# A change to a kernel

A Trainium2 kernel in Tile for eight cores. Each change is traced through the code before it is run; then its result is given, and at the end why.

## The inputs

From the reference program:

~~~python
D_MODEL = 1024
BATCH = 1
SEQ = 2048
DEPTH = 1
HEAD_DIM = 64
W_A = D_MODEL // 4
W_B = D_MODEL // 2
W_C = D_MODEL // 4
NH_A = W_A // HEAD_DIM
NH_B = W_B // HEAD_DIM
NG_C = 4
G_C = W_C // NG_C
N_HEADS_TOTAL = NH_A + NH_B + W_C // HEAD_DIM
MIX_WIDTH = W_A + W_B + W_C
IN_COLS = 2 * W_A + 3 * W_B + W_C
CHUNK = 128
SB_BLOCK = 128
POOL_WINDOWS = (2, 4, 8, 16)
D_FF = ((8 * D_MODEL // 3) + 127) // 128 * 128
CONV_WIDTH = 3
EPS = 1e-6
kernel_name = "hybrid_sgu_stickbreak_pool_convffn"
_drawn_inputs = setup_float32
def setup_float32(seed: int = 0) -> dict:
    key = jax.random.key(0)
    ks = jax.random.split(key, 16)
    f32 = jnp.float32
    def nrm(k, shape, scale):
        return jax.random.normal(k, shape, f32) * scale
    return {
        "x": nrm(ks[0], (BATCH, SEQ, D_MODEL), 1.0),
        "norm1_g": 1.0 + nrm(ks[1], (DEPTH, D_MODEL), 0.05),
        "w_in": nrm(ks[2], (DEPTH, D_MODEL, IN_COLS), D_MODEL ** -0.5),
        "sgu_norm_g": 1.0 + nrm(ks[3], (DEPTH, W_A), 0.05),
        "sgu_w": nrm(ks[4], (DEPTH, NH_A, CHUNK, CHUNK), 0.05),
        "sgu_b": 1.0 + nrm(ks[5], (DEPTH, NH_A, CHUNK), 0.05),
        "pool_w": nrm(ks[6], (DEPTH, NG_C, G_C, G_C), G_C ** -0.5),
        "pool_scale": 1.0 + nrm(ks[7], (DEPTH, W_C), 0.05),
        "mix_norm_g": 1.0 + nrm(ks[8], (DEPTH, MIX_WIDTH), 0.05),
        "w_o": nrm(ks[9], (DEPTH, MIX_WIDTH, D_MODEL), MIX_WIDTH ** -0.5),
        "norm2_g": 1.0 + nrm(ks[10], (DEPTH, D_MODEL), 0.05),
        "w_up": nrm(ks[11], (DEPTH, D_MODEL, 2 * D_FF), D_MODEL ** -0.5),
        "conv_w": nrm(ks[12], (DEPTH, CONV_WIDTH, 2 * D_FF), CONV_WIDTH ** -0.5),
        "conv_b": nrm(ks[13], (DEPTH, 2 * D_FF), 0.01),
        "w_down": nrm(ks[14], (DEPTH, D_FF, D_MODEL), D_FF ** -0.5),
        "final_g": 1.0 + nrm(ks[15], (D_MODEL,), 0.05),
    }
def setup_float32(seed=0):
    import zlib
    import numpy as np
    out = dict(_drawn_inputs(seed))
    spreads = {}
    factors = {'sgu_norm_g': 8.0, 'sgu_b': 7.794, 'pool_scale': 3.039, 'conv_b': 8.0}
    for name, (base, spread) in spreads.items():
        noise = np.random.default_rng([zlib.crc32(name.encode()), seed]).standard_normal(out[name].shape)
        drawn = base * np.exp(spread * noise) if base else spread * noise
        out[name] = __import__('jax').numpy.asarray(drawn.astype(out[name].dtype))
    for name, factor in factors.items():
        out[name] = (out[name] * factor).astype(out[name].dtype)
    return out
def setup_inputs():
    return {k: jnp.asarray(v).astype(jnp.bfloat16) for k, v in setup_float32(0).items()}
~~~

## The kernel

This version passes the check below.

~~~python
from concourse import mybir, bass
F32 = mybir.dt.float32
BF16 = mybir.dt.bfloat16
AF = mybir.ActivationFunctionType
ALU = mybir.AluOpType
AX = mybir.AxisListType
P = 128
GROUPS = [list(range(8))]
EPS = 1e-6
NF = 22
def input_shard_spec():
    return {}
def _after(tc, later, earlier, why):
    tc.add_manual_dep(
        later.ins,
        earlier.ins.name,
        mybir.DependencyInfo(mybir.DependencyClass.NoSync, mybir.DependencyReason.DATA),
        reason=why,
    )
def kernel(tc, ins, outs):
    nc = tc.nc
    mm = nc.tensor.matmul
    out = outs[0]
    x = ins["x"]
    pid_sp = nc.sync.partition_id()
    pid_v = nc.vector.partition_id()
    from contextlib import ExitStack
    with ExitStack() as es:
        const = es.enter_context(tc.sbuf_pool(name="const", bufs=1))
        wts = es.enter_context(tc.sbuf_pool(name="wts", bufs=1))
        act = es.enter_context(tc.sbuf_pool(name="act", bufs=1))
        small = es.enter_context(tc.sbuf_pool(name="small", bufs=1))
        work = es.enter_context(tc.sbuf_pool(name="work", bufs=2))
        pmm = es.enter_context(tc.psum_pool(name="pmm", bufs=2))
        attn_psum = ExitStack()
        psz = attn_psum.enter_context(tc.psum_pool(name="psz", bufs=2))
        pav = attn_psum.enter_context(tc.psum_pool(name="pav", bufs=2))
        reg = es.enter_context(tc.sbuf_pool(name="reg", bufs=1))
        es.enter_context(tc.manual_schedule(engines={mybir.EngineType.PE}))
        class Region:
            def __init__(self, at, end):
                self.at, self.end = at, end
            def tile(self, shape, dtype, name):
                n = 4 if dtype == F32 else 2
                for d in shape[1:]:
                    n *= d
                t = reg.tile(shape, dtype, name=name, offset=self.at)
                self.at += -(-n // 32) * 32
                assert self.at <= self.end, name
                return t
        SP_BYTES, ALL_BYTES, WO_BYTES = 34816, 34816 + 40960, 34816 + 40960 + 16384
        REG_BYTES = WO_BYTES + 16384
        win = Region(SP_BYTES, ALL_BYTES)
        early = Region(9216, SP_BYTES)
        def _sync(later, earlier):
            tc.add_manual_dep(
                later.ins,
                earlier.ins.name,
                mybir.DependencyInfo(mybir.DependencyClass.Sync, mybir.DependencyReason.DATA),
                reason="bulk loads keep out of the way of the exchanges",
            )
        front = ExitStack()
        front.enter_context(tc.manual_schedule(engines={mybir.EngineType.DVE, mybir.EngineType.Activation}))
        xb = [act.tile([P, 1024], BF16, name=f"x{b}") for b in range(2)]
        w_in = ins["w_in"]
        stage = Region(ALL_BYTES, WO_BYTES).tile([P, 8, 1024], BF16, name="stage")
        w_qk = win.tile([P, 8, 8, 128], BF16, name="w_qk")
        w_v = win.tile([P, 8, 512], BF16, name="w_v")
        w_a = win.tile([P, 8, 512], BF16, name="w_a")
        win.at = SP_BYTES + 34816
        w_p = win.tile([P, 8, 256], BF16, name="w_p")
        wi = w_in[0].rearrange("(k p) c -> p k c", p=P)
        send = [early.tile([P, 8, 192], BF16, name=f"send{b}") for b in range(2)]
        early.at = SP_BYTES - 5632
        hT_all = act.tile([P, 2, 8, P], BF16, name="hT", tag="hT")
        hT = [hT_all[:, b, :, :] for b in range(2)]
        rowsg = early.tile([P, P], BF16, name="rowsg")
        rows1 = early.tile([P, P], BF16, name="rows1")
        rows2 = early.tile([P, P], BF16, name="rows2")
        sguw = early.tile([P, 4, P], BF16, name="sguw")
        xh = early.tile([P, 1024], BF16, name="xh")
        hTh = act.tile([P, 8, P], BF16, name="hTh", tag="yT1")
        heat = Region(0, 9216).tile([P, 512], BF16, name="heat")
        nc.vector.memset(heat[:], 1.0)
        warm = pav.tile([P, 512], F32, name="warm", tag="av")
        def heating(n):
            for _ in range(n):
                mm(warm[:], heat[:, 0:128], heat[:], start=True, stop=True)
        heating(12)
        nc.vector.memset(rowsg[:], 0.0)
        nc.vector.memset(rows1[:], 0.0)
        nc.vector.memset(rows2[:], 0.0)
        nc.scalar.dma_start(out=rowsg[0:8, :], in_=ins["norm1_g"][0].rearrange("(k p) -> k p", p=P))
        def load_x(b):
            nc.sync.dma_start(out=xb[b][:], in_=x[0, bass.ds(pid_sp * 128 + 1024 * b, 128), :])
        load_x(0)
        for c in range(4):
            nc.sync.dma_start(out=stage[:, 2 * c:2 * c + 2, :], in_=wi[:, 2 * c:2 * c + 2, 512:1536])
            if c == 2:
                load_x(1)
        nc.gpsimd.memset(xh[:], 0.0)
        for c in range(2):
            nc.sync.dma_start(out=w_v[:, 4 * c:4 * c + 4, :], in_=wi[:, 4 * c:4 * c + 4, 1536:2048])
        for c in range(2):
            nc.sync.dma_start(out=w_a[:, 4 * c:4 * c + 4, :], in_=wi[:, 4 * c:4 * c + 4, 0:512])
        nc.sync.dma_start(out=xh[0:16, :], in_=x[0, bass.ds(((pid_sp + 15) & 15) * 128 + 112, 16), :])
        nc.sync.dma_start(out=xh[16:32, :], in_=x[0, bass.ds(pid_sp * 128 + 1008, 16), :])
        second = []
        def dma2(**kw):
            second.append(nc.sync.dma_start(**kw))
        cw = ins["conv_w"]
        dma2(out=rows1[8:16, :], in_=ins["norm2_g"][0].rearrange("(k p) -> k p", p=P))
        dma2(out=rows1[16:24, :], in_=ins["mix_norm_g"][0].rearrange("(k p) -> k p", p=P))
        dma2(out=rows1[24:28, :], in_=ins["sgu_b"][0])
        dma2(out=sguw[:], in_=ins["sgu_w"][0].rearrange("h t s -> t h s"))
        sgug = const.tile([P, 256], BF16, name="sgug")
        dma2(out=sgug[:], in_=ins["sgu_norm_g"][0].partition_broadcast(P))
        dma2(out=w_p[:], in_=wi[:, :, 2048:2304])
        pscale = const.tile([P, 256], BF16, name="pscale")
        dma2(out=pscale[:], in_=ins["pool_scale"][0].partition_broadcast(P))
        poolw = const.tile([P, 2, 64], BF16, name="poolw")
        for g in range(4):
            dma2(out=poolw[64 * (g % 2):64 * (g % 2) + 64, g // 2, :], in_=ins["pool_w"][0, g])
        dma2(out=rows1[28:72, :], in_=ins["conv_b"][0].rearrange("(k p) -> k p", p=P))
        dma2(out=rows1[72:116, :], in_=cw[0, 0].rearrange("(k p) -> k p", p=P))
        dma2(out=rows2[0:44, :], in_=cw[0, 1].rearrange("(k p) -> k p", p=P))
        dma2(out=rows2[44:88, :], in_=cw[0, 2].rearrange("(k p) -> k p", p=P))
        fing = const.tile([P, 1024], BF16, name="fing")
        dma2(out=fing[:], in_=ins["final_g"][:].partition_broadcast(P))
        wup_d = ins["w_up"][0].rearrange("(k p) c -> p k c", p=P)
        NG = 6
        w_up = []
        late = Region(SP_BYTES, ALL_BYTES)
        g2reg = Region(WO_BYTES, REG_BYTES)
        bulk = []
        def bulk_dma(out_, in_):
            d = nc.sync.dma_start(out=out_, in_=in_)
            if len(bulk) >= 2:
                _sync(d, bulk[-2])
            for g in gate:
                _sync(d, g)
            bulk.append(d)
        gate = []
        def hold(inst):
            gate[:] = [inst]
        def load_up(g):
            n = min(4, NF - 4 * g) * P
            pair = []
            for h in range(2):
                t = (wts if g < 2 else g2reg if g == 2 else late).tile([P, 8, n], BF16, name=f"wup{g}_{h}")
                for k in range(0, 8, 4):
                    bulk_dma(t[:, k:k + 4, :], wup_d[:, k:k + 4, 2816 * h + 512 * g:2816 * h + 512 * g + n])
                pair.append(t)
            w_up.append(pair)
        def select01(t, pattern, base, cm, op=ALU.is_ge, inv=0.0, src=1.0):
            nc.gpsimd.memset(t, src)
            nc.gpsimd.affine_select(out=t, in_=t, pattern=pattern, compare_op=op, fill=inv, base=base, channel_multiplier=cm)
        ident = const.tile([P, P], BF16, name="ident")
        select01(ident[:], [[1, P]], 0, -1, op=ALU.is_equal)
        shift = const.tile([P, P], BF16, name="shift")
        select01(shift[:], [[1, P]], -64, -1, op=ALU.is_equal)
        tri = const.tile([P, P], BF16, name="tri")
        select01(tri[:], [[-1, P]], 0, 1, src=-8.0)
        never = const.tile([P, P], BF16, name="never")
        select01(never[:], [[1, P]], 0, -1, op=ALU.is_gt, inv=-1e30, src=0.0)
        nhalf = const.tile([P, 8], F32, name="nhalf")
        nc.gpsimd.memset(nhalf[:], -0.5)
        idx8 = small.tile([P, 8], F32, name="idx8")
        nc.gpsimd.iota(idx8[:], pattern=[[1, 8]], base=0, channel_multiplier=0, allow_small_or_imprecise_dtypes=True)
        gv = const.tile([P, 8], F32, name="gv")
        tp = pmm.tile([P, P], BF16, name="tpv", tag="mm")
        nc.tensor.transpose(tp[:], rowsg[:], ident[:])
        nc.vector.tensor_copy(gv[:], tp[:, 0:8])
        g1 = gv[:]
        def rms_scale(src, name):
            scr = work.tile([P, 1024], BF16, name="scr", tag="scr", bufs=1)
            ss = small.tile([P, 1], F32, name=f"ss_{name}")
            nc.scalar.activation(scr[:], src, AF.Square, scale=1.0 / 32, accum_out=ss[:])
            ms = small.tile([P, 1], F32, name=f"ms_{name}")
            nc.vector.tensor_scalar(ms[:], ss[:], EPS, None, ALU.add)
            rs = small.tile([P, 1], F32, name=f"rs_{name}")
            nc.gpsimd.tensor_tensor(rs[:], ms[:], nhalf[:, 0:1], ALU.pow)
            return rs
        def transpose_scale(src, dst, g, n=P, parts=(0, 1)):
            for c in parts:
                tp = pmm.tile([P, 4, P], BF16, name="tp", tag="mm")
                for k in range(4):
                    nc.tensor.transpose(tp[:, k, :], src[:, 512 * c + P * k:512 * c + P * k + P], ident[:])
                last = nc.vector.tensor_tensor(dst[:, 4 * c:4 * c + 4, :], tp[:, :, 0:n], g[:, 4 * c:4 * c + 4].unsqueeze(2).to_broadcast([P, 4, n]), ALU.mult)
            return last
        nc.gpsimd.memset(hTh[:], 0.0)
        def scaled(src, name):
            rs = rms_scale(src[:], name)
            xn = work.tile([P, 1024], BF16, name="xn")
            nc.vector.tensor_scalar(xn[:], src[:], rs[:], None, ALU.mult)
            return xn
        recv_all = act.tile([P, 16, 192], BF16, name="recv_all", tag="recv_gT")
        recv = [recv_all[:, 8 * b:8 * b + 8, :] for b in range(2)]
        def arrange(copy, c, q):
            copy(w_qk[:, 2 * c:2 * c + 2, :, 64 * q:64 * q + 64], stage[:, 2 * c:2 * c + 2, 512 * q:512 * q + 512].rearrange("p k (h d) -> p k h d", d=64))
        def qk_part(b, k):
            if k == 0:
                qk_ps[b] = [pav.tile([P, 4, P], F32, name="psqk", tag="av") for _ in range(2)]
            for h in range(8):
                mm(qk_ps[b][h // 4][:, h % 4, :], w_qk[:, k, h, :], hT[b][:, k, :], start=(k == 0 and h % 4 == 0), stop=(k == 7), skip_group_check=True)
            if k == 7:
                nc.vector.tensor_copy(send[b][:, 0:4, 0:128], qk_ps[b][0][:])
                nc.scalar.copy(send[b][:, 4:8, 0:128], qk_ps[b][1][:])
        def v_part(b):
            v_mm(b, range(8))
            send_qkv(b)
        def v_mm(b, ks):
            if ks[0] == 0:
                v_ps[b] = pmm.tile([P, 512], F32, name="pv", tag="mm")
            for k in ks:
                mm(v_ps[b][:], hT[b][:, k, :], w_v[:, k, :], start=(k == 0), stop=(k == 7))
        def send_qkv(b):
            pv = v_ps[b]
            sent = nc.vector.tensor_copy(send[b][:, :, 128:192], pv[:].rearrange("p (h d) -> p h d", d=64))
            if b == 0:
                for d in second:
                    _sync(d, sent)
            with tc.collective(replica_groups=GROUPS, shared_outs=[recv[b]], sems=1, stream=f"qkv{b}") as cc:
                inc = cc.remote_dma_broadcast_einops(recv[b], send[b][:], remote_sem=cc.sems[0], rearrange="R P S F -> S P R F")
                cc.wait_inc(cc.sems[0], inc, acquire=[recv[b]])
        qk_ps, v_ps = [None, None], [None, None]
        xn0 = scaled(xb[0], "x0")
        heating(2)
        arrange(nc.scalar.copy, 0, 1)
        arrange(nc.vector.tensor_copy, 0, 0)
        normed = transpose_scale(xn0, hT[0], g1)
        arrange(nc.scalar.copy, 1, 1)
        arrange(nc.vector.tensor_copy, 1, 0)
        heating(4)
        for k in range(4):
            qk_part(0, k)
        arrange(nc.scalar.copy, 2, 1)
        arrange(nc.vector.tensor_copy, 2, 0)
        for k in range(4, 6):
            qk_part(0, k)
        xn1 = scaled(xb[1], "x1")
        arrange(nc.vector.tensor_copy, 3, 0)
        arrange(nc.vector.tensor_copy, 3, 1)
        transpose_scale(xn1, hT[1], g1)
        for k in range(6, 8):
            qk_part(0, k)
        breg = Region(WO_BYTES, REG_BYTES)
        ph = breg.tile([P, 256], BF16, name="ph")
        def halo_square():
            halo_rs.append(rms_scale(xh[:], "xh"))
        def halo_scale():
            xn = work.tile([P, 1024], BF16, name="xn")
            nc.vector.tensor_scalar(xn[:], xh[:], halo_rs[0][:], hmask[:], ALU.mult, ALU.mult)
            halo_rs.append(xn)
        def halo_t(c):
            transpose_scale(halo_rs[1], hTh[:, :, 0:32], g1, 32, (c,))
        halo_rs = []
        def halo_pool():
            php = pmm.tile([P, 256], F32, name="php", tag="mm")
            for k in range(8):
                mm(php[:], hTh[:, k, :], w_p[:, k, :], start=(k == 0), stop=(k == 7))
            nc.vector.tensor_copy(ph[:], php[:])
        gelus = []
        btiles = [
            {
                n: breg.tile(shape, dt, name=f"{n}{b}")
                for n, shape, dt in (
                    ("uv", [P, 512], F32), ("sqv", [P, 4, 64], F32), ("vg", [P, 256], BF16),
                    ("yac", [P, 8, 64], F32), ("pb", [P, 256], BF16), ("dT", [P, 2, P], BF16), ("yn", [P, 512], BF16),
                )
            }
            for b in range(2)
        ]
        rates = {}
        def head_rate(src, name):
            sq = work.tile([P, 8, 64], F32, name="sq", tag="scr", bufs=1)
            nc.scalar.activation(sq[:], src, AF.Square, scale=0.125)
            ss = small.tile([P, 8], F32, name=f"hs_{name}")
            nc.vector.tensor_reduce(ss[:], sq[:], AX.X, ALU.add)
            nc.vector.tensor_scalar(ss[:], ss[:], EPS, None, ALU.add)
            rates[name] = small.tile([P, 8], F32, name=f"hr_{name}")
            nc.gpsimd.tensor_tensor(rates[name][:], ss[:], nhalf[:], ALU.pow)
        def head_scale(src, dst, name):
            nc.vector.tensor_tensor(dst, src, rates[name][:].unsqueeze(2).to_broadcast([P, 8, 64]), ALU.mult)
        pas = [None, None]
        def gate_in(b, half):
            if half == 0:
                pas[b] = pmm.tile([P, 512], F32, name="pa", tag="mm")
            for k in range(4 * half, 4 * half + 4):
                mm(pas[b][:], hT[b][:, k, :], w_a[:, k, :], start=(k == 0), stop=(k == 7))
            if half == 1:
                nc.vector.tensor_copy(btiles[b]["uv"][:], pas[b][:])
        def gelu(b):
            uv = btiles[b]["uv"]
            gelus.append(nc.scalar.activation(uv[:], uv[:], AF.Gelu))
        def pool_in(b):
            pp = pmm.tile([P, 256], F32, name="pp", tag="mm")
            for k in range(8):
                mm(pp[:], hT[b][:, k, :], w_p[:, k, :], start=(k == 0), stop=(k == 7))
            nc.vector.tensor_copy(btiles[b]["pb"][:], pp[:])
        sgu_rs = []
        def sgu_square(b):
            uv, sq = btiles[b]["uv"], btiles[b]["sqv"]
            v4 = uv[:, 256:512].rearrange("p (h d) -> p h d", d=64)
            nc.vector.tensor_tensor(sq[:], v4, v4, ALU.mult)
            ss = small.tile([P, 4], F32, name=f"sgs{b}")
            nc.vector.tensor_reduce(ss[:], sq[:], AX.X, ALU.add)
            nc.vector.tensor_scalar(ss[:], ss[:], 1.0 / 64, EPS, ALU.mult, ALU.add)
            rs = small.tile([P, 4], F32, name=f"sgr{b}")
            nc.gpsimd.tensor_tensor(rs[:], ss[:], nhalf[:, 0:4], ALU.pow)
            sgu_rs.append(rs)
        def sgu_scale(b):
            uv, sq, vg = btiles[b]["uv"], btiles[b]["sqv"], btiles[b]["vg"]
            v4 = uv[:, 256:512].rearrange("p (h d) -> p h d", d=64)
            nc.vector.tensor_tensor(sq[:], v4, sgu_rs[b][:].unsqueeze(2).to_broadcast([P, 4, 64]), ALU.mult)
            nc.vector.tensor_tensor(vg[:], sq[:].rearrange("p h d -> p (h d)"), sgug[:], ALU.mult)
        def sgu_mix(b):
            bt = btiles[b]
            uv, vg, yac = bt["uv"], bt["vg"], bt["yac"]
            pss = pmm.tile([P, 4, 64], F32, name="pss", tag="mm")
            for h in range(4):
                mm(pss[:, h, :], wmT[:, h, :], vg[:, 64 * h:64 * h + 64], start=(h == 0), stop=True, skip_group_check=True)
            nc.vector.tensor_tensor(yac[:, 0:4, :], pss[:], sgub.unsqueeze(2).to_broadcast([P, 4, 64]), ALU.add)
            nc.vector.tensor_tensor(yac[:, 0:4, :], yac[:, 0:4, :], uv[:, 0:256].rearrange("p (h d) -> p h d", d=64), ALU.mult)
        def gate_rate(b):
            head_rate(btiles[b]["yac"][:], f"ac{b}")
        def gate_scale(b):
            head_scale(btiles[b]["yac"][:], btiles[b]["yn"][:].rearrange("p (h d) -> p h d", d=64), f"ac{b}")
        def sgu_out(b):
            yn = btiles[b]["yn"]
            tp = pmm.tile([P, 4, P], BF16, name="tpy", tag="mm")
            for k in range(4):
                nc.tensor.transpose(tp[:, k, :], yn[:, P * k:P * k + P], ident[:])
            for a in range(2):
                gsl = gm[:, 6 * a:6 * a + 2].unsqueeze(2).to_broadcast([P, 2, P])
                nc.vector.tensor_tensor(yT[b][:, 6 * a:6 * a + 2, :], tp[:, 2 * a:2 * a + 2, :], gsl, ALU.mult)
        def pool_mix(b):
            bt = btiles[b]
            pb, dT = bt["pb"], bt["dT"]
            for q in range(2):
                pd = pmm.tile([P, 2, P], F32, name="pd", tag="mm")
                mm(pd[:], pb[:, P * q:P * q + P], band[b][:, 2 * q:2 * q + 2, :], start=True, stop=False)
                mm(pd[:, :, 0:16], ph[:, P * q:P * q + P], hband[b][:, 2 * q:2 * q + 2, :], start=False, stop=True)
                nc.vector.tensor_copy(dT[0:64, q, :], pd[0:64, 0, :])
                nc.vector.tensor_copy(dT[64:128, q, :], pd[64:128, 1, :])
        def pool_out(b):
            dT, yac = btiles[b]["dT"], btiles[b]["yac"]
            pc = pmm.tile([P, 2, P], F32, name="pc", tag="mm")
            for q in range(2):
                mm(pc[:, q, :], dT[:, q, :], pw[:, q, :], start=(q == 0), stop=True, skip_group_check=True)
            nc.vector.tensor_copy(yac[:, 4:8, :], pc[:].rearrange("p q (h d) -> p (q h) d", d=64))
        spp = [Region(0, 9216), Region(9216, SP_BYTES)]
        q2 = [None, None]
        sp = {}
        barrier = []
        yb_recv = [act.tile([P, 8, 64], BF16, name=f"ybr{b}") for b in range(2)]
        def phase(insts_prev, inst):
            for p_ in insts_prev:
                _after(tc, inst, p_, "activation table order")
        shifted = []
        areg = Region(SP_BYTES, ALL_BYTES)
        acc = {}
        def attn_prep(b):
            t = act.tile([P, 1024], BF16, name=f"q2_{b}", tag=f"qx{b}")
            for c in range(2):
                ps = psz.tile([P, 512], F32, name="psq", tag="z") if b == 0 else pmm.tile([P, 512], F32, name="psq", tag="mm")
                shifted.append(mm(ps[:], shift[:], recv[b][:, 4 * c:4 * c + 4, 0:128], start=True, stop=True))
                copy = nc.vector.tensor_copy if c == 0 else nc.scalar.copy
                copy(t[:, 512 * c:512 * c + 512], ps[:])
            for i in range(8 * b + 7, 8 * b - 1, -1):
                lo = 128 * i - 1024 * b
                a = areg.tile([P, 1024 - lo], BF16, name=f"acc{i}")
                nc.sync.dma_start(out=a[64:128, :], in_=t[64:128, lo:1024])
                nc.gpsimd.memset(a[0:64, 0:128], 0.0)
                acc[b, i] = a[:]
            if b == 1:
                a = areg.tile([P, 8, 1024], BF16, name="accs")
                nc.sync.dma_start(out=a[64:128, :, :], in_=t[64:128, :].unsqueeze(1).to_broadcast([64, 8, 1024]))
                for i in range(8):
                    acc[b, i] = a[:, i, :]
            q2[b] = t
        def kmat(i):
            return recv[i // 8][:, i % 8, 0:128]
        def chunks(lo):
            return [(max(lo, 512 * c), 512 * c + 512) for c in range(2) if 512 * c + 512 > lo]
        def attn_soft(b, i):
            lo = max(0, 128 * i - 1024 * b)
            ps = psz.tile([P, 1024], F32, name="z1", tag="z")
            for a, e in chunks(lo):
                mm(ps[:, a:e], kmat(i), q2[b][:, a:e], start=True, stop=True, skip_group_check=True)
            if i >= 8 * b:
                mm(ps[:, lo:lo + 128], ident[:], never[:], start=False, stop=True, skip_group_check=True)
            t = spp[b].tile([P, 1024 - lo], BF16, name=f"sp{b}_{i}")
            last = nc.scalar.activation(t[:], ps[:, lo:1024], AF.Softplus, scale=0.125)
            sp[b, i] = t
            if i > 0:
                sums.append((b, i, t, 1024 - lo))
            phase(barrier, last)
            softs.append(last)
        def add_sums(b, i, t, w):
            fold = work.tile([64, 1024], BF16, name="fold", bufs=2)
            nxt = acc[b, i - 1][0:64, -w:]
            nc.gpsimd.tensor_copy(fold[:, 0:w], t[64:128, :])
            if i == 8 * b + 7:
                nc.vector.tensor_tensor(nxt, fold[:, 0:w], t[0:64, :], ALU.add)
            else:
                nc.vector.tensor_tensor(fold[:, 0:w], fold[:, 0:w], t[0:64, :], ALU.add)
                nc.vector.tensor_tensor(nxt, acc[b, i][0:64, :], fold[:, 0:w], ALU.add)
        softs, exps = [], []
        def scores(b, i):
            lo = max(0, 128 * i - 1024 * b)
            s = sp[b, i]
            ps = psz.tile([P, 1024], F32, name="z2", tag="z")
            for a, e in chunks(lo):
                mm(ps[:, a:e], kmat(i), acc[b, i][:, a - lo:e - lo], start=True, stop=False, skip_group_check=True)
            if i >= 8 * b:
                mm(ps[:, lo:lo + 128], ident[:], never[:], start=False, stop=False, skip_group_check=True)
            for a, e in chunks(lo):
                mm(ps[:, a:e], tri[:], s[:, a - lo:e - lo], start=False, stop=True, skip_group_check=True)
            att = work.tile([P, 1024], BF16, name="att", bufs=3)
            ex = nc.scalar.activation(att[:, lo:1024], ps[:, lo:1024], AF.Exp, scale=0.125)
            phase(barrier, ex)
            exps.append(ex)
            return att
        av = [None, None]
        def values(b, i, att):
            if i == 8 * b + 7:
                av[b] = pav.tile([P, 8, 64], F32, name="av", tag="av")
            lo = max(0, 128 * i - 1024 * b)
            for j in range(7, lo // 128 - 1, -1):
                mm(av[b][:, j, :], att[:, 128 * j:128 * j + 128], recv[i // 8][:, i % 8, 128:192], start=(i == 8 * b + 7 and j == 7), stop=(i == 0), skip_group_check=True)
        def send_y(b):
            ysend = work.tile([P, 8, 64], BF16, name="ybs", tag="th")
            head_scale(av[b][:], ysend[:], f"b{b}")
            with tc.collective(replica_groups=GROUPS, shared_outs=[yb_recv[b]], sems=1, stream=f"y{b}") as cc:
                inc = cc.remote_dma_broadcast_einops(yb_recv[b], ysend[:], remote_sem=cc.sems[0], rearrange="R P S F -> S P R F")
                cc.wait_inc(cc.sems[0], inc, acquire=[yb_recv[b]])
        x2 = [None, None]
        halo = [act.tile([P, 9, 16], BF16, name=f"halo{b}") for b in range(2)]
        nc.gpsimd.memset(halo[0][:, 0, :], 0.0)
        def mix_t(b):
            tp = pmm.tile([P, 4, P], BF16, name="tpb", tag="mm")
            yb = yb_recv[b].rearrange("p h d -> p (h d)")
            for k in range(4):
                arrived = nc.tensor.transpose(tp[:, k, :], yb[:, P * k:P * k + P], ident[:])
            nc.vector.tensor_tensor(yT[b][:, 2:6, :], tp[:], gm[:, 2:6].unsqueeze(2).to_broadcast([P, 4, P]), ALU.mult)
            x2[b] = act.tile([P, 1024], F32, name=f"x2_{b}", tag=f"qx{b}")
            hold(arrived)
        def mix_o(b, c):
            po = pmm.tile([P, 512], F32, name="po", tag="mm")
            order = (0, 1, 6, 7, 2, 3, 4, 5)
            for n, k in enumerate(order):
                mm(po[:], yT[b][:, k, :], w_o[:, k, 512 * c:512 * c + 512], start=(n == 0), stop=(n == 7))
            nc.vector.tensor_tensor(x2[b][:, 512 * c:512 * c + 512], po[:], xb[b][:, 512 * c:512 * c + 512], ALU.add)
        mixed = [None, None]
        def mix_rate(b):
            rates[f"m{b}"] = rms_scale(x2[b][:], f"m{b}")
        def mix_scale(b):
            mixed[b] = work.tile([P, 1024], BF16, name="xn")
            nc.vector.tensor_scalar(mixed[b][:], x2[b][:], rates[f"m{b}"][:], None, ALU.mult)
        def mix_norm(b):
            transpose_scale(mixed[b], h2T[b][:, :, 2:130], g2)
            hs = small.tile([P, 8, 2], BF16, name=f"hs{b}")
            nc.vector.tensor_copy(hs[:], h2T[b][:, :, 128:130])
            if b == 1:
                nc.vector.tensor_copy(halo[1][:, 0, :], halo[0][:, 8, :])
            dst = halo[b][:, 1:9, :]
            with tc.collective(replica_groups=GROUPS, shared_outs=[dst], sems=1, stream=f"halo{b}") as cc:
                inc = cc.remote_dma_broadcast_einops(dst, hs[:].rearrange("p k c -> p (k c)"), remote_sem=cc.sems[0], repeat="R p f -> S p R f")
                cc.wait_inc(cc.sems[0], inc, acquire=[dst])
            nc.vector.tensor_copy(h2T[b][:, :, 0:2], halo[b][:, bass.ds(pid_v, 1), :].rearrange("p o (k c) -> p (o k) c", c=2))
        gT = [None]
        ffn_last = [None]
        silus = []
        def ffn(g, halves):
            if gT[0] is None:
                gT[0] = act.tile([P, NF, 2, P], BF16, name="gT", tag="recv_gT")
            hs = slice(halves[0], halves[-1] + 1)
            nh = len(halves)
            for j0 in range(4 * g, min(4 * g + 4, NF), 2):
                zc = [work.tile([P, 2, 2, P], BF16, name=f"zc{h}") for h in range(2)]
                for j in (j0, j0 + 1):
                    jj = j - 4 * g
                    for h in range(2):
                        pu = pff.tile([P, 2, 130], F32, name="pu", tag="pu")
                        for k in range(8):
                            ffn_last[0] = mm(pu[:, 0:nh, :], w_up[g][h][:, k, P * jj:P * jj + P], h2T_all[:, hs, k, :], start=(k == 0), stop=(k == 7), skip_group_check=True)
                        w0, w1, w2, bb = conv_scalars(h, j)
                        t1 = work.tile([P, 2, P], F32, name="t1", bufs=3)[:, 0:nh]
                        nc.scalar.activation(t1, pu[:, 0:nh, 2:130], AF.Identity, scale=w2, bias=bb)
                        nc.vector.scalar_tensor_tensor(t1, pu[:, 0:nh, 1:129], w1, t1, ALU.mult, ALU.add)
                        nc.vector.scalar_tensor_tensor(zc[h][:, j - j0, 0:nh], pu[:, 0:nh, 0:128], w0, t1, ALU.mult, ALU.add)
                th = work.tile([P, 2, 2, P], BF16, name="th", tag="th")
                phase(exps, nc.scalar.activation(th[:, :, 0:nh], zc[0][:, :, 0:nh], AF.Silu))
                nc.vector.tensor_tensor(gT[0][:, j0:j0 + 2, hs], th[:, :, 0:nh], zc[1][:, :, 0:nh], ALU.mult)
        ereg = Region(SP_BYTES, ALL_BYTES)
        def down(b):
            every = ereg.tile([P, 8, 1024], BF16, name=f"every{b}")
            x3 = x2[b]
            for c in range(2):
                pd = pmm.tile([P, 512], F32, name="pdn", tag="mm")
                for j in range(NF):
                    mm(pd[:], gT[0][:, j, b, :], w_dn[min(j // 7, 2)][:, j - 7 * min(j // 7, 2), 512 * c:512 * c + 512], start=(j == 0), stop=(j == NF - 1))
                nc.vector.tensor_tensor(x3[:, 512 * c:512 * c + 512], pd[:], x2[b][:, 512 * c:512 * c + 512], ALU.add)
            rs = rms_scale(x3[:], f"f{b}")
            o = work.tile([P, 1024], BF16, name="o", tag="scr", bufs=1)
            nc.vector.scalar_tensor_tensor(o[:], x3[:], rs[:], fing[:], ALU.mult, ALU.mult)
            with tc.collective(replica_groups=GROUPS, shared_outs=[every[:]], sems=1, stream=f"out{b}") as cc:
                inc = cc.remote_dma_broadcast_einops(every[:], o[:], remote_sem=cc.sems[0], repeat="R p f -> S p R f")
                cc.wait_inc(cc.sems[0], inc, acquire=[every[:]])
            nc.sync.dma_start(out=out[0, 1024 * b:1024 * b + 1024, :].rearrange("(r p) f -> p r f", p=P), in_=every[:])
        pos = const.tile([P, 4, 16], F32, name="pos")
        setup = nc.gpsimd.iota(pos[:], pattern=[[0, 4], [1, 16]], base=1, channel_multiplier=0, allow_small_or_imprecise_dtypes=True)
        _after(tc, setup, normed, "activations first")
        pidf = const.tile([P, 1], F32, name="pidf")
        nc.vector.tensor_copy(pidf[:], idx8[:, bass.ds(pid_v, 1)])
        pid128 = small.tile([P, 1], F32, name="pid128")
        _after(tc, nc.vector.tensor_scalar(pid128[:], pidf[:], 128.0, None, ALU.mult), normed, "activations first")
        hmask = const.tile([P, 1], F32, name="hmask")
        hm = small.tile([P, 1], F32, name="hm")
        _after(tc, nc.gpsimd.memset(hm[:], 1.0), normed, "activations first")
        nc.gpsimd.affine_select(out=hm[:], in_=hm[:], pattern=[[0, 1]], compare_op=ALU.is_ge, fill=0.0, base=-16, channel_multiplier=1)
        nc.vector.tensor_tensor(hmask[:], hm[:], pidf[:], ALU.max)
        nc.vector.tensor_scalar(hmask[:], hmask[:], 1.0, None, ALU.min)
        band = [win.tile([P, 4, P], BF16, name=f"band{b}") for b in range(2)]
        hband = [breg.tile([P, 4, 16], BF16, name=f"hband{b}") for b in range(2)]
        b01 = early.tile([P, 4, P], BF16, name="b01")
        h01 = [early.tile([P, 4, 16], BF16, name=f"h01_{b}") for b in range(2)]
        invc = early.tile([P, 4, 16], F32, name="invc")
        tmpb = early.tile([P, 4, 16], F32, name="tmpb")
        WINDOWS = (2, 4, 8, 16)
        _after(tc, nc.gpsimd.memset(b01[:], 1.0), normed, "activations first")
        nc.gpsimd.affine_select(out=b01[:], in_=b01[:], pattern=[[0, 4], [1, P]], compare_op=ALU.is_ge, fill=0.0, base=0, channel_multiplier=-1)
        for b in range(2):
            select01(h01[b][:], [[0, 4], [0, 16]], 15 + 16 * b, -1)
        for g, w in enumerate(WINDOWS):
            nc.gpsimd.affine_select(out=b01[:, g, :], in_=b01[:, g, :], pattern=[[-1, P]], compare_op=ALU.is_ge, fill=0.0, base=w - 1, channel_multiplier=1)
            for b in range(2):
                nc.gpsimd.affine_select(out=h01[b][:, g, :], in_=h01[b][:, g, :], pattern=[[-1, 16]], compare_op=ALU.is_ge, fill=0.0, base=w - 17 - 16 * b, channel_multiplier=1)
            nc.vector.tensor_scalar(invc[:, g, :], pos[:, g, :], pid128[:], float(w), ALU.add, ALU.min)
        nc.vector.reciprocal(invc[:], invc[:])
        nc.vector.tensor_tensor(tmpb[:], b01[:, :, 0:16], invc[:], ALU.mult)
        def bands():
            for g, w in enumerate(WINDOWS):
                nc.vector.scalar_tensor_tensor(band[1][:, g, :], b01[:, g, :], 1.0 / w, ident[:], ALU.mult, ALU.subtract)
                nc.vector.tensor_scalar(hband[1][:, g, :], h01[1][:, g, :], 1.0 / w, None, ALU.mult)
            nc.vector.tensor_copy(band[0][:], band[1][:])
            nc.vector.tensor_tensor(band[0][:, :, 0:16], tmpb[:], ident[:, 0:16].unsqueeze(1).to_broadcast([P, 4, 16]), ALU.subtract)
            nc.vector.tensor_tensor(hband[0][:], h01[0][:], invc[:], ALU.mult)
        pw = const.tile([P, 2, P], BF16, name="pw")
        nc.gpsimd.memset(pw[:], 0.0)
        def pool_weights():
            for g in range(4):
                a, q = 64 * (g % 2), g // 2
                nc.vector.tensor_tensor(pw[a:a + 64, q, a:a + 64], poolw[a:a + 64, q, :], pscale[a:a + 64, 64 * g:64 * g + 64], ALU.mult)
        v_part(0)
        halo_square()
        table = small.tile([P, 1], F32, name="table")
        nc.scalar.activation(table[:], nhalf[:, 0:1], AF.Softplus)
        bands()
        halo_scale()
        for k in range(8):
            qk_part(1, k)
        attn_prep(0)
        sums = []
        def settle(n):
            while len(sums) > n:
                add_sums(*sums.pop(0))
        ahead = {
            6: [lambda: v_mm(1, range(0, 4))],
            5: [lambda: v_mm(1, range(4, 8)), lambda: send_qkv(1)],
            2: [pool_weights],
            1: [lambda: attn_prep(1)],
        }
        for i in range(7, -1, -1):
            attn_soft(0, i)
            for fn in ahead.get(i, ()):
                fn()
            settle(2)
        vec = const.tile([P, 256], F32, name="vec")
        wmT = const.tile([P, 4, P], BF16, name="wmT")
        def vectors():
            for i, r in enumerate((rows1, rows2)):
                tp = pmm.tile([P, P], BF16, name="tpv", tag="mm")
                nc.tensor.transpose(tp[:], r[:], ident[:])
                nc.vector.tensor_copy(vec[:, P * i:P * i + P], tp[:])
        def gates():
            tp = pmm.tile([P, 4, P], BF16, name="tpw", tag="mm")
            for h in range(4):
                nc.tensor.transpose(tp[:, h, :], sguw[:, h, :], ident[:])
            nc.vector.tensor_copy(wmT[:], tp[:])
            nc.gpsimd.affine_select(out=wmT[:], in_=wmT[:], pattern=[[0, 4], [1, P]], compare_op=ALU.is_ge, fill=0.0, base=0, channel_multiplier=-1)
        fill = {
            12: [lambda: floor(0)],
            11: [vectors],
            10: [gates],
            8: [lambda: floor(1)],
            7: [lambda: gate_in(0, 0)],
            6: [lambda: gate_in(0, 1)],
            5: [lambda: gate_in(1, 0)],
            4: [lambda: gate_in(1, 1)],
        }
        def floor(b):
            k = recv[b][0:64, :, 0:128]
            nc.vector.tensor_scalar(k, k, 0.0, -8.0, ALU.mult, ALU.add)
        for i in range(15, -1, -1):
            attn_soft(1, i)
            for fn in fill.get(i, ()):
                fn()
            settle(4)
        gelu(0)
        gelu(1)
        phase(softs, gelus[0])
        phase(softs, gelus[1])
        _after(tc, nc.scalar.activation(table[:], nhalf[:, 0:1], AF.Exp), gelus[1], "activation table order")
        pool_in(0)
        pool_in(1)
        halo_t(0)
        halo_t(1)
        g2, gm = vec[:, 8:16], vec[:, 16:24]
        sgub = vec[:, 24:28]
        def conv_scalars(h, j):
            f = 22 * h + j
            return vec[:, 72 + f:73 + f], vec[:, 128 + f:129 + f], vec[:, 172 + f:173 + f], vec[:, 28 + f:29 + f]
        barrier = list(gelus)
        hold(shifted[2])
        for g in range(2):
            load_up(g)
        w_o = Region(ALL_BYTES, WO_BYTES).tile([P, 8, 1024], BF16, name="w_o")
        for k in range(0, 8, 2):
            bulk_dma(w_o[:, k:k + 2, :], ins["w_o"][0].rearrange("(k p) c -> p k c", p=P)[:, k:k + 2, :])
        fill = {
            (0, 7): [halo_pool, lambda: settle(3)],
            (0, 6): [lambda: sgu_square(0), lambda: settle(2)],
            (0, 5): [lambda: pool_mix(0), lambda: sgu_square(1)],
            (0, 4): [lambda: pool_mix(1), lambda: settle(1)],
            (0, 3): [lambda: sgu_scale(0), lambda: settle(0)],
            (0, 2): [lambda: pool_out(0), lambda: sgu_scale(1)],
            (0, 1): [lambda: pool_out(1)],
            (1, 15): [lambda: head_rate(av[0][:], "b0")],
            (1, 14): [lambda: sgu_mix(0), lambda: sgu_mix(1)],
            (1, 13): [lambda: gate_rate(0)],
            (1, 12): [lambda: send_y(0), lambda: gate_rate(1)],
            (1, 11): [lambda: gate_scale(0)],
            (1, 10): [lambda: sgu_out(0), lambda: gate_scale(1)],
            (1, 9): [lambda: sgu_out(1)],
            (1, 7): [lambda: mix_t(0)],
            (1, 6): [lambda: mix_o(0, 0)],
            (1, 5): [lambda: mix_o(0, 1)],
            (1, 4): [lambda: mix_rate(0)],
            (1, 3): [lambda: mix_scale(0)],
            (1, 2): [lambda: mix_norm(0)],
        }
        yT = [act.tile([P, 8, P], BF16, name=f"yT{b}", tag=f"yT{b}") for b in range(2)]
        h2T_all = act.tile([P, 2, 8, 130], BF16, name="h2T", tag="hT")
        h2T = [h2T_all[:, b, :, :] for b in range(2)]
        behind = None
        for b in range(2):
            for i in range(8 * b + 7, -1, -1):
                att = scores(b, i)
                if behind:
                    values(*behind)
                for fn in fill.get((b, i), ()):
                    fn()
                behind = (b, i, att)
        values(*behind)
        head_rate(av[1][:], "b1")
        front.close()
        send_y(1)
        load_up(2)
        attn_psum.close()
        pff = es.enter_context(tc.psum_pool(name="pff", bufs=6, reuse_waits="tile"))
        ffn(0, (0,))
        ffn(1, (0,))
        mix_t(1)
        mix_o(1, 0)
        mix_o(1, 1)
        for g in range(3, NG):
            load_up(g)
        wdn_d = ins["w_down"][0].rearrange("(k p) c -> p k c", p=P)
        dreg = Region(0, SP_BYTES)
        w_dn = []
        for c in (0, 7):
            w_dn.append(dreg.tile([P, 7, 1024], BF16, name=f"wdn{c}"))
            for k in (0, 2, 4):
                n = 3 if k == 4 else 2
                bulk_dma(w_dn[-1][:, k:k + n, :], wdn_d[:, c + k:c + k + n, :])
        w_dn.append(Region(ALL_BYTES, WO_BYTES).tile([P, 8, 1024], BF16, name="wdn14"))
        for k in range(0, 8, 2):
            bulk_dma(w_dn[-1][:, k:k + 2, :], wdn_d[:, 14 + k:16 + k, :])
        mix_rate(1)
        mix_scale(1)
        ffn(2, (0,))
        mix_norm(1)
        for g in range(3):
            ffn(g, (1,))
        for g in range(3, NG):
            ffn(g, (0, 1))
        down(0)
        down(1)
~~~

## The check

Each version is built for the chip and then run in the instruction-level simulator with its race detector on. The run must end, and the outputs must be finite and agree with the reference within bounds. A version can fail by a data race, a semaphore race, a deadlock, NaN or inf, wrong values, a read of memory that it has not written, or a refusal by the build. The simulator fills memory that was never written with NaN and refuses most reads of bytes that still belong to an earlier tile. Tile gives a tile its slot at its first write; tiles of one tag take their slots in the order in which the code first writes them, while other ready work may be reordered; a deadlock over slots is found when the kernel is built. The race detector takes semaphore waits and drains, with what follows from them, as order. Queue order serves between TensorE's matmuls and transposes, except in the row-tile case below; on another engine it does not order a compute instruction's write after an earlier compute instruction's read, whatever the distance. It also counts as data races, when nothing orders them, two engines on one PSUM bank and 32-partition quadrant, reads included; two matmuls from different row tiles of one tiling mode into one bank and quadrant; and two Pool instructions in which different Q7 cores both read or both write the same 16 partitions, the cores being counted from each operand's start partition. A wait on an engine's compute instruction covers its earlier compute instructions. Most reads of SBUF or PSUM bytes last written under another tensor's name are refused, padding included.

## Change 1, to the kernel above

~~~diff
--- before.py
+++ after.py
@@ -203,9 +203,9 @@
                 qk_ps[b] = [pav.tile([P, 4, P], F32, name="psqk", tag="av") for _ in range(2)]
             for h in range(8):
                 mm(qk_ps[b][h // 4][:, h % 4, :], w_qk[:, k, h, :], hT[b][:, k, :], start=(k == 0 and h % 4 == 0), stop=(k == 7), skip_group_check=True)
-            if k == 7:
-                nc.vector.tensor_copy(send[b][:, 0:4, 0:128], qk_ps[b][0][:])
-                nc.scalar.copy(send[b][:, 4:8, 0:128], qk_ps[b][1][:])
+        def qk_out(b):
+            nc.vector.tensor_copy(send[b][:, 0:4, 0:128], qk_ps[b][0][:])
+            nc.scalar.copy(send[b][:, 4:8, 0:128], qk_ps[b][1][:])
         def v_part(b):
             v_mm(b, range(8))
             send_qkv(b)
@@ -244,6 +244,7 @@
         transpose_scale(xn1, hT[1], g1)
         for k in range(6, 8):
             qk_part(0, k)
+        qk_out(0)
         breg = Region(WO_BYTES, REG_BYTES)
         ph = breg.tile([P, 256], BF16, name="ph")
         def halo_square():
@@ -400,7 +401,8 @@
         def add_sums(b, i, t, w):
             fold = work.tile([64, 1024], BF16, name="fold", bufs=2)
             nxt = acc[b, i - 1][0:64, -w:]
-            nc.gpsimd.tensor_copy(fold[:, 0:w], t[64:128, :])
+            copy = nc.vector.tensor_copy if b == 1 and i < 5 else nc.gpsimd.tensor_copy
+            copy(fold[:, 0:w], t[64:128, :])
             if i == 8 * b + 7:
                 nc.vector.tensor_tensor(nxt, fold[:, 0:w], t[0:64, :], ALU.add)
             else:
@@ -468,31 +470,39 @@
             with tc.collective(replica_groups=GROUPS, shared_outs=[dst], sems=1, stream=f"halo{b}") as cc:
                 inc = cc.remote_dma_broadcast_einops(dst, hs[:].rearrange("p k c -> p (k c)"), remote_sem=cc.sems[0], repeat="R p f -> S p R f")
                 cc.wait_inc(cc.sems[0], inc, acquire=[dst])
+        def halo_in(b):
             nc.vector.tensor_copy(h2T[b][:, :, 0:2], halo[b][:, bass.ds(pid_v, 1), :].rearrange("p o (k c) -> p (o k) c", c=2))
         gT = [None]
         ffn_last = [None]
         silus = []
-        def ffn(g, halves):
+        pending = []
+        def finish():
+            while pending:
+                j0, hs, nh, zc = pending.pop(0)
+                th = work.tile([P, 2, 2, P], BF16, name="th", tag="th")
+                phase(exps, nc.scalar.activation(th[:, :, 0:nh], zc[0][:, :, 0:nh], AF.Silu))
+                nc.vector.tensor_tensor(gT[0][:, j0:j0 + 2, hs], th[:, :, 0:nh], zc[1][:, :, 0:nh], ALU.mult)
+        def ffn(u, halves):
             if gT[0] is None:
                 gT[0] = act.tile([P, NF, 2, P], BF16, name="gT", tag="recv_gT")
             hs = slice(halves[0], halves[-1] + 1)
             nh = len(halves)
-            for j0 in range(4 * g, min(4 * g + 4, NF), 2):
-                zc = [work.tile([P, 2, 2, P], BF16, name=f"zc{h}") for h in range(2)]
-                for j in (j0, j0 + 1):
-                    jj = j - 4 * g
-                    for h in range(2):
-                        pu = pff.tile([P, 2, 130], F32, name="pu", tag="pu")
-                        for k in range(8):
-                            ffn_last[0] = mm(pu[:, 0:nh, :], w_up[g][h][:, k, P * jj:P * jj + P], h2T_all[:, hs, k, :], start=(k == 0), stop=(k == 7), skip_group_check=True)
-                        w0, w1, w2, bb = conv_scalars(h, j)
-                        t1 = work.tile([P, 2, P], F32, name="t1", bufs=3)[:, 0:nh]
-                        nc.scalar.activation(t1, pu[:, 0:nh, 2:130], AF.Identity, scale=w2, bias=bb)
-                        nc.vector.scalar_tensor_tensor(t1, pu[:, 0:nh, 1:129], w1, t1, ALU.mult, ALU.add)
-                        nc.vector.scalar_tensor_tensor(zc[h][:, j - j0, 0:nh], pu[:, 0:nh, 0:128], w0, t1, ALU.mult, ALU.add)
-                th = work.tile([P, 2, 2, P], BF16, name="th", tag="th")
-                phase(exps, nc.scalar.activation(th[:, :, 0:nh], zc[0][:, :, 0:nh], AF.Silu))
-                nc.vector.tensor_tensor(gT[0][:, j0:j0 + 2, hs], th[:, :, 0:nh], zc[1][:, :, 0:nh], ALU.mult)
+            g, j0 = u // 2, 2 * u
+            zc = [work.tile([P, 2, 2, P], BF16, name=f"zc{h}") for h in range(2)]
+            for j in (j0, j0 + 1):
+                jj = j - 4 * g
+                for h in range(2):
+                    pu = pff.tile([P, 2, 130], F32, name="pu", tag="pu")
+                    for k in range(8):
+                        ffn_last[0] = mm(pu[:, 0:nh, :], w_up[g][h][:, k, P * jj:P * jj + P], h2T_all[:, hs, k, :], start=(k == 0), stop=(k == 7), skip_group_check=True)
+                    w0, w1, w2, bb = conv_scalars(h, j)
+                    t1 = work.tile([P, 2, P], F32, name="t1", bufs=3)[:, 0:nh]
+                    nc.scalar.activation(t1, pu[:, 0:nh, 2:130], AF.Identity, scale=w2, bias=bb)
+                    nc.vector.scalar_tensor_tensor(t1, pu[:, 0:nh, 1:129], w1, t1, ALU.mult, ALU.add)
+                    nc.vector.scalar_tensor_tensor(zc[h][:, j - j0, 0:nh], pu[:, 0:nh, 0:128], w0, t1, ALU.mult, ALU.add)
+                if j == j0:
+                    finish()
+            pending.append((j0, hs, nh, zc))
         ereg = Region(SP_BYTES, ALL_BYTES)
         def down(b):
             every = ereg.tile([P, 8, 1024], BF16, name=f"every{b}")
@@ -562,6 +572,8 @@
         for k in range(8):
             qk_part(1, k)
         attn_prep(0)
+        qk_out(1)
+        gate_in(0, 0)
         sums = []
         def settle(n):
             while len(sums) > n:
@@ -577,6 +589,7 @@
             for fn in ahead.get(i, ()):
                 fn()
             settle(2)
+        gate_in(0, 1)
         vec = const.tile([P, 256], F32, name="vec")
         wmT = const.tile([P, 4, P], BF16, name="wmT")
         def vectors():
@@ -595,10 +608,8 @@
             11: [vectors],
             10: [gates],
             8: [lambda: floor(1)],
-            7: [lambda: gate_in(0, 0)],
-            6: [lambda: gate_in(0, 1)],
-            5: [lambda: gate_in(1, 0)],
-            4: [lambda: gate_in(1, 1)],
+            6: [lambda: gate_in(1, 0)],
+            3: [lambda: gate_in(1, 1)],
         }
         def floor(b):
             k = recv[b][0:64, :, 0:128]
@@ -650,6 +661,7 @@
             (1, 4): [lambda: mix_rate(0)],
             (1, 3): [lambda: mix_scale(0)],
             (1, 2): [lambda: mix_norm(0)],
+            (1, 0): [lambda: halo_in(0)],
         }
         yT = [act.tile([P, 8, P], BF16, name=f"yT{b}", tag=f"yT{b}") for b in range(2)]
         h2T_all = act.tile([P, 2, 8, 130], BF16, name="h2T", tag="hT")
@@ -665,17 +677,30 @@
                 behind = (b, i, att)
         values(*behind)
         head_rate(av[1][:], "b1")
-        front.close()
-        send_y(1)
         load_up(2)
         attn_psum.close()
         pff = es.enter_context(tc.psum_pool(name="pff", bufs=6, reuse_waits="tile"))
         ffn(0, (0,))
+        send_y(1)
         ffn(1, (0,))
+        ffn(2, (0,))
         mix_t(1)
+        ffn(3, (0,))
         mix_o(1, 0)
         mix_o(1, 1)
-        for g in range(3, NG):
+        load_up(3)
+        mix_rate(1)
+        ffn(4, (0,))
+        mix_scale(1)
+        ffn(5, (0,))
+        mix_norm(1)
+        for u in (6, 7):
+            ffn(u, (0,))
+        finish()
+        halo_in(1)
+        ffn(0, (1,))
+        hold(ffn_last[0])
+        for g in range(4, NG):
             load_up(g)
         wdn_d = ins["w_down"][0].rearrange("(k p) c -> p k c", p=P)
         dreg = Region(0, SP_BYTES)
@@ -688,13 +713,11 @@
         w_dn.append(Region(ALL_BYTES, WO_BYTES).tile([P, 8, 1024], BF16, name="wdn14"))
         for k in range(0, 8, 2):
             bulk_dma(w_dn[-1][:, k:k + 2, :], wdn_d[:, 14 + k:16 + k, :])
-        mix_rate(1)
-        mix_scale(1)
-        ffn(2, (0,))
-        mix_norm(1)
-        for g in range(3):
-            ffn(g, (1,))
-        for g in range(3, NG):
-            ffn(g, (0, 1))
+        for u in range(1, 8):
+            ffn(u, (1,))
+        for u in range(8, 11):
+            ffn(u, (0, 1))
+        finish()
         down(0)
         down(1)
+        front.close()
~~~

### Trace

1. The diff in order.
- `qk_out(b)` takes over the two copies from `qk_ps[b]` (tag "av") to `send[b]`. It is called after `qk_part(0, 7)`, and for b=1 after `attn_prep(0)`.
- `add_sums` copies `fold` on VectorE when b=1 and i<5.
- `mix_norm` loses the h2T column copy, now `halo_in(b)`, called at (1,0) and after `ffn(7,(0,))`.
- `ffn(u)` covers two j; the Silu and product move to `finish()` through `pending` (tags zc0, zc1, th).
- `gate_in(0,0)` and `gate_in(0,1)` move around the first softplus loop. `gate_in(1,*)` moves from fills 5 and 4 to 6 and 3 (tag "mm", `w_a`, `uv`).
- `send_y(1)` comes after `attn_psum.close()` and `ffn(0,(0,))`.
- `load_up(3)`, `load_up(4)` and `load_up(5)` are re-placed, with a new `hold(ffn_last[0])`. `front.close()` goes last, so VectorE and ScalarE keep code order to the end.

2. `qk_out`. Does anything read `send[b]` before it is whole? `send_qkv(0)` is in `v_part(0)`, after `qk_out(0)`. `send_qkv(1)` is in `ahead[5]`, after `qk_out(1)`. The two "av" slots of `qk_ps[1]` stay full through `attn_prep(0)`, whose `psq` uses tag "z" for b=0. `attn_prep(0)` waits for `recv[0]`, whose sends precede this point on every core, so no core waits for a later instruction of another.

3. Tag "mm", two slots. `pas[0]` is first written after `qk_out(1)` and is freed by the `uv` copy after the loop. In between, `v_ps[1]` (i=6, 5) takes the other slot, freed by `send_qkv(1)`. Then the two `psq` tiles of `attn_prep(1)` follow one another in it, the second after the VectorE copy of the first. Slots come from a free pool, so one slot suffices. No other start=True enters the bank of `pas[0]`, so the sum resumed at k=4 stands. `uv` lies in `breg`, its own bytes there unused before.

4. `w_a` against `areg`. `w_a` is at SP+24576..32768. `areg` uses 9216 + 9216 bytes, then `accs` at SP+18432..34816, over `w_a`. The first write of `accs` must therefore wait for `gate_in(1,1)`, now at i=3. Which VectorE instruction writes `accs` first? With `settle(4)`, i=13 pops (0,2), i=12 (0,1), i=11 (1,15), and from there i pops (1,i+4). At i=4 it pops (1,8), writing `acc[1,7]`, which is in `accs`. That add precedes `gate_in(1,1)` in code, a possible cycle.

5. Following it: VectorE stalls at that add until TensorE passes `gate_in(1,1)`. Before that, TensorE needs the z slot for i=3, freed by Softplus (1,5), an earlier ScalarE instruction. `pas[1]` has held its slot since i=6, and `gate_in(1,1)` comes before its own `uv` copy. Nothing TensorE needs lies behind the stalled add. A stall results, but no cycle, even if VectorE and ScalarE share one order.

6. `fold` on VectorE. The last pops are (1,4)..(1,1) at `settle(3)` to `settle(0)`, all with i<5. The copy goes from partitions 64:128 to 0:64 with one SBUF input, so the two-input quadrant rule the Trainium skill gives for VectorE does not apply. The following add has both inputs at partition 0. Tile adds the read-after-write wait.

7. `halo_in`. `halo_in(0)` writes h2T columns 0:2 at (1,0), before `ffn(0,(0,))`. `halo_in(1)` precedes `ffn(0,(1,))`. Earlier calls read only `h2T_all[:, 0:1]`. `mix_norm(1)` copies `halo[0][:, 8, :]` after its arrival. No column is read unwritten.

8. `finish`. While `ffn(u)` fills one zc pair, `pending` holds the other; `finish()` after j0 frees it before `ffn(u+1)` asks. Two slots suffice. Tag "th": `ysend` of b=1 may hold one slot while `th` uses the other. `finish()` precedes `ffn(0,(1,))`, and one precedes `down(0)`, so `gT` is complete: u=0..7 for both halves, 8..10 together, j up to 21. The first `gT` write comes after the last `values`, which frees `recv_all`.

9. `send_y(1)` after the close: `head_scale(av[1][:], ...)` reads PSUM of a closed pool. `pff` has six banks: psz gave four, pav two. `ffn(0,(0,))` asks for 2 j × 2 h = 4 `pu` tiles. If they take the psz banks, opened first, they need only Exp to finish. The next `pu` tiles fall on pav's banks, in `ffn(1)`, written in code after `head_scale`; `reuse_waits="tile"` then makes the tile on `av[1]`'s bank wait for that read. VectorE runs `head_scale` after `ffn(0)`'s own work, which needs no pav bank. Were `av[1]`'s bank among the first four, TensorE would wait for `head_scale` behind VectorE work that needs that very matmul: a deadlock. The pool's slot order and its treatment of a read after the close are not printed. With the stated release rule (on all accessors) and psz opened first, the order closes.

10. Loads. `w_up[3]` is appended before `ffn(6)`, 4 and 5 before `ffn(8)`. `late` holds 16384 + 16384 + 8192 = 40960 bytes, exactly its span. `hold(ffn_last[0])` names an earlier matmul. The third `w_dn` tile overlaps `w_o`, last read by `mix_o(1,1)`, already issued ahead of it.

11. Tail in fixed order. `mix_t(1)` waits for y1, sent after `ffn(0)`; `mix_rate`, `mix_scale`, `mix_norm` follow their inputs on each engine. `halo_in(1)` waits for a send already issued on every core. The `down` calls read after their loads.

12. No fault is certain. The riskiest access is the read of `av[1]` after `attn_psum.close()`; the four tiles of `ffn(0)` against psz's four banks and `reuse_waits="tile"` close it. Next is the `accs` stall, closed by TensorE's independence from that add. The forecast is a pass, with deadlock as the main alternative.

Verdict before the run: it passes the check (chance of passing: 67 in 100).

### Result

The version deadlocked.

~~~text
concourse.bass_interp.DeadlockException: Deadlock detected!
Core 0, ins I-1393, BassTilePoolBoundary (release boundary of pool pav) from kernel.py::681 deadlocked waiting for instruction I-1454, InstTensorTensor from kernel.py::285 to complete in instruction I-1393
Core 0, ins I-1393, BassTilePoolBoundary (release boundary of pool pav) from kernel.py::681 deadlocked waiting for instruction I-2953, BassTileRelease from test.py::541 to start in instruction I-1393
Core 0, ins I-1395, BassTilePoolBoundary (alloc boundary of pool pff) from kernel.py::682 deadlocked waiting for instruction I-1393, BassTilePoolBoundary (release boundary of pool pav) from kernel.py::681 to start in instruction I-1395
Core 0, ins I-1402, InstMatmult from kernel.py::497 deadlocked waiting for instruction I-1395, BassTilePoolBoundary (alloc boundary of pool pff) from kernel.py::682 to complete in instruction I-1402
Core 0, ins I-1403, InstMatmult from kernel.py::497 deadlocked waiting for instruction I-1395, BassTilePoolBoundary (alloc boundary of pool pff) from kernel.py::682 to complete in instruction I-1403
Core 0, ins I-1403, InstMatmult from kernel.py::497 deadlocked waiting for instruction I-1402, InstMatmult from kernel.py::497 to start in instruction I-1403
Core 0, ins I-1404, InstMatmult from kernel.py::497 deadlocked waiting for instruction I-1403, InstMatmult from kernel.py::497 to start in instruction I-1404
Core 0, ins I-1405, InstMatmult from kernel.py::497 deadlocked waiting for instruction I
~~~

## Trying a fix

Step 9 names the read of `av[1]` after the close but clears it by counting banks, which does not decide it. The message says that pav's release boundary, I-1393 (`attn_psum.close()`), waits for I-1454, the multiply of `head_scale`, and that pff's allocation boundary, I-1395, waits for I-1393. So even `ffn(0, (0,))`, matmul I-1402 onward, waits for `head_scale`. VectorE keeps code order and has `ffn(0, (0,))`'s convolution work, which needs those matmuls, in front of `head_scale`. The line that set this off is `send_y(1)` moved below `ffn(0, (0,))`. The printed message is cut after I-1405. The last read of `av[1]` must precede the close; moving `send_y(1)` alone does that and keeps everything else. No other psz or pav tile is read after the close.

~~~diff
--- before.py
+++ after.py
@@ -678,9 +678,9 @@
         values(*behind)
         head_rate(av[1][:], "b1")
+        send_y(1)
         load_up(2)
         attn_psum.close()
         pff = es.enter_context(tc.psum_pool(name="pff", bufs=6, reuse_waits="tile"))
         ffn(0, (0,))
-        send_y(1)
         ffn(1, (0,))
         ffn(2, (0,))
~~~

`head_scale` now stands directly behind `head_rate` on VectorE and needs only finished values and the rate from Pool, so pav's release and then pff's allocation can complete before `ffn(0, (0,))`. In tag "th", `ysend` comes before every `th` and two slots remain enough. What weighs against a pass is what the deadlock hid: the delayed Silu, the later loads, and VectorE and ScalarE held in code order to the end. Their slot counts close on paper. Chance of passing: 84 in 100.

The patched version passed the check.

The run confirms that this order ends with right values in the check; it was not run on a chip. The patch cures the fault for the check. It gives up one part of the change, the scaling and sending of `av[1]` behind `ffn(0, (0,))`. "must precede the close" is stronger than shown: the message only requires the read to come before that call's VectorE work, and a place between was not tried.

## Why change 1 failed

The deciding rule comes from the message. The alloc boundary of `pff`, opened after the close in the space of the closed pools, waits for the release boundary of `pav` as a whole, and the first `pu` matmuls wait for that alloc boundary, although `pff` has `reuse_waits="tile"`. Before the change, `send_y(1)` stood ahead of both the close and `ffn(0, (0,))`, so the last read of `av[1]` needed nothing from the new pool. The change also moves `front.close()` to the end, which keeps VectorE in code order past this point, so the convolution work of `ffn(0, (0,))` must come before `head_scale`, and that closes the cycle. This last link is read from the code: the message is cut before any line that shows it.

On a chip. The build stops while the instructions are being ordered, so no program exists and nothing reaches a chip.

The trace in hindsight. Step 9 went wrong. It found the right read, the right order on VectorE and even the form of the deadlock. It then closed the matter with "If they take the psz banks, opened first, they need only Exp to finish". That assumed release by bank, though the same step admitted that the pool's slot order and its treatment of a read after the close "are not printed". Step 12 rested the pass on this. The printed order was warning enough: close, open `pff`, write its tiles in `ffn(0, (0,))`, and only then the last read of a closed pool's tile, on an engine held to code order.

Step 4 was incomplete. It asked only which VectorE instruction writes `accs` first, and answered that rightly, but the first writer of all is `nc.sync.dma_start(out=a[64:128, :, :], ...)` in `attn_prep(1)`. By the rule for overlapping tiles placed by offset, that DMA, too, waits for `w_a`'s last reader. The patched version keeps both writers and passed, which bears out step 5's finding of no cycle and shows that the DMA closes none either.

To carry over. When a change moves a read of a pool's tile past that pool's close, check whether an engine kept in code order must first finish work that needs a pool opened after the close. While the build orders the instructions, count the whole pool's release as the wait for a pool opened in the closed pool's space, even with `reuse_waits="tile"`.
